# A change to a kernel

A Trainium2 kernel in raw Bass. Each change is traced through the code before it is run; then its result is given, and at the end why.

## The inputs

From the reference program:

~~~python
D_MODEL = 1024
BATCH = 1
SEQ = 256
DEPTH = 1
DEC_BATCH = 8
DEC_SEQ = 8
PAST_LEN = 2048
PAGE_SIZE = 128
M_HEADS = 4
M_V = (2 * D_MODEL) // M_HEADS
M_QK = M_V // 2
M_QK_W = M_HEADS * M_QK
M_V_W = M_HEADS * M_V
S_INNER = 2 * D_MODEL
S_HEADDIM = 64
S_HEADS = S_INNER // S_HEADDIM
S_GROUPS = 4
S_HPG = S_HEADS // S_GROUPS
S_STATE = 128
S_CONV_CH = S_INNER + 2 * S_GROUPS * S_STATE
CONV_W = 4
D_FF = 2816
CHUNK = 128
EPS = 1e-6
N_MOD = 9
SPLITS = (M_QK_W, M_QK_W, M_V_W, M_V_W, M_HEADS, M_HEADS, S_INNER, S_CONV_CH, S_HEADS, D_MODEL, D_MODEL)
IN_W = 2 * M_QK_W + 2 * M_V_W + 2 * M_HEADS + S_INNER + S_CONV_CH + S_HEADS + 2 * D_MODEL
kernel_name = 'hybrid_mlstm_ssd_macaron_adaln_step'
~~~

The reference program's inputs, by name, type and shape:

~~~text
x_prompt: float32 [1, 256, 1024]
x_sample: float32 [8, 8, 1024]
c_prompt: float32 [1, 1024]
c_sample: float32 [8, 1024]
state_mlstm_C: float32 [1, 8, 4, 256, 512]
state_mlstm_n: float32 [1, 8, 4, 256]
state_mlstm_m: float32 [1, 8, 4]
state_mlstm_conv: float32 [1, 8, 3, 2048]
state_ssm: float32 [1, 8, 32, 64, 128]
state_ssm_conv: float32 [1, 8, 3, 3072]
ada_w: float32 [1, 1024, 9216]
ada_b: float32 [1, 9216]
norm_ff1: float32 [1, 1024]
ff1_w1: float32 [1, 1024, 2816]
ff1_w3: float32 [1, 1024, 2816]
ff1_w2: float32 [1, 2816, 1024]
norm_mix: float32 [1, 1024]
w_in: float32 [1, 1024, 13352]
m_conv_w: float32 [1, 4, 2048]
m_conv_b: float32 [1, 2048]
m_if_b: float32 [1, 8]
m_head_g: float32 [1, 2048]
w_pa: float32 [1, 2048, 1024]
s_conv_w: float32 [1, 4, 3072]
s_conv_b: float32 [1, 3072]
s_dt_bias: float32 [1, 32]
s_A_log: float32 [1, 32]
s_D: float32 [1, 32]
s_norm_g: float32 [1, 2048]
w_pb: float32 [1, 2048, 1024]
w_out: float32 [1, 1024, 1024]
norm_ff2: float32 [1, 1024]
ff2_w1: float32 [1, 1024, 2816]
ff2_w3: float32 [1, 1024, 2816]
ff2_w2: float32 [1, 2816, 1024]
final_norm: float32 [1024]
~~~

## The kernel

This version passes the check below. Parts that the changes do not touch are left out, as marked.

~~~python
import concourse.bass as bass
from concourse import mybir
from contextlib import ExitStack
FP32 = mybir.dt.float32
F32R = mybir.dt.float32r
ACT = mybir.ActivationFunctionType
ALU = mybir.AluOpType
AX = mybir.AxisListType
D = 1024
TP, SB, ST = 256, 8, 8
TS = SB * ST
T = TP + TS
KD = D // 128
DFF = 2816
KF = DFF // 128
NSEQ = 1 + SB
NMOD = 9
# ... lines 18 to 26 left out
SLOTS = 4
# ... lines 28 to 31 left out
SAMPLE_ORDER = (0, 4, 1, 5, 2, 6, 3, 7)
IN_OFF = {"q": 0, "k": 1024, "v": 2048, "mo": 4096, "if": 6144, "z": 6152, "xbc": 8200, "dt": 11272, "ga": 11304, "gb": 12328}
ADA_HEAD = (4, 5, 6, 7, 0, 1, 2, 3)
# ... lines 35 to 49 stand in the diff
PA_ORDER = (0, 2, 4, 6, 1, 3, 5, 7) + tuple(range(8, 16))
PART_ORDER = (0, 2, 4, 1, 3, 5) + tuple(range(6, 16))
STEP_SLOTS = (1, 2, 4, 5)
# ... lines 53 to 55 left out
XBC_FIRST = tuple(range(16, 24)) + tuple(range(4))
PHASE_UNITS = ((("xbc", 4), ("ga", 0)), (("xbc", 8), ("z", 0)), (("xbc", 12), ("z", 4)), (("gb", 0), ("z", 8)))
TAIL_UNITS = (("z", 12), ("ga", 4), ("gb", 4))
def ada_place(p):
    return ADA_HEAD.index(p) if p < len(ADA_HEAD) else len(ADA_HEAD) + (p - len(ADA_HEAD)) // 2
# ... lines 61 to 64 left out
def high_at(norm, kc):
    return ROWS_BEFORE[norm] + HIGH_AT[norm][kc]
# ... lines 67 to 70 left out
        self.name, self.q, self.kc, self.split = name, q, kc, split
        self.own, self.part = divmod(q, parts)
        self.parts, self.opens, self.closes = parts, self.part == 0, self.part == parts - 1
        self.rows = range(self.part * kc, (self.part + 1) * kc)
class Stream:
# ... lines 76 to 83 left out
    def __init__(self, order):
        self.units, self.panels, self.split_units, self.at = [], [], [], {}
        panel_at, bank_at = {}, {}
        bank, uses = 3, [0] * 4
        self.left_by, slot_of, panels_in, kept = {}, {}, [[] for _ in range(SLOTS)], False
        for name, q in order:
            tiles, parts, kc, per_panel, split = self.SHAPES[name]
            u = Unit(name, q, tiles, parts, kc, split)
            u.n, u.done = len(self.units), len(self.units) + 1
            u.j, u.new_panel = q % per_panel, q % per_panel == 0
            if u.new_panel:
                panel_at[name, q // per_panel] = len(self.panels)
                self.panels.append([])
            u.panel = panel_at[name, q // per_panel]
            self.panels[u.panel].append(u)
            if u.new_panel:
                if (name, q) == KEPT_FROM:
                    self.kept_slot = min(range(SLOTS), key=lambda s: panels_in[s][-1])
# ... lines 102 to 110 stand in the diff
            u.width, u.chunks = (256, kc) if parts == 1 else (128, kc * per_panel)
            if split:
                u.split_no = len(self.split_units)
                self.split_units.append(u)
# ... lines 115 to 123 left out
            u.uses_after = tuple(uses)
# ... lines 125 to 128 left out
    def range(self, first, last):
        return self.units[self.at[first].n:self.at[last].n + 1]
# ... lines 131 to 160 left out
class Chain:
    def __init__(self, eng, sem):
        self.eng, self.sem, self.n = eng, sem, 0
    def link(self, ins):
        self.inc(ins)
        self.settle()
    def inc(self, ins):
        ins.then_inc(self.sem, 1)
        self.n = self.n + 1
    def settle(self):
        self.eng.wait_ge(self.sem, self.n)
def build(nc, io, out):
    st = Stream(unit_order())
    units = st.units
    ctx = ExitStack()
    with ctx:
        def sb(name, shape, dtype=FP32):
            return ctx.enter_context(nc.sbuf_tensor(name, shape, dtype))
        def sem(name):
            return ctx.enter_context(nc.semaphore(name))
        ident = sb("ident", [128, 128])
# ... lines 182 to 198 left out
        mod = sb("mod", [128, NMOD * KD, NSEQ])
        gain = sb("gain", [128, KD, NSEQ])
# ... lines 201 to 209 left out
        x_t = sb("x_t", [128, KD, T])
        u_hi, u_lo = (sb(n, [128, KD, T], F32R) for n in ("u_hi", "u_lo"))
# ... lines 212 to 218 left out
        rs = sb("rs", [128, T])
# ... lines 220 to 259 left out
        def part(off, *shape):
            n = 1
            for s in shape:
                n *= s
            used[0] = max(used[0], off + n)
            assert off + n <= ARENA, off + n
            v = arena[:, off:off + n]
            if len(shape) == 2:
                v = v.rearrange("p (a b) -> p a b", b=shape[1])
            if len(shape) == 3:
                v = v.rearrange("p (a b c) -> p a b c", b=shape[1], c=shape[2])
            return v
# ... lines 272 to 276 left out
        kp = [[rounded(f"kp{g}_{h}", (zone1, zone2)[g][h] + 1024, DK) for h in range(MH)] for g in range(2)]
        vp = [[rounded(f"vp{g}_{h}", zone2[h] + 512 * g, DV) for h in range(MH)] for g in range(2)]
        kpm = [rounded(f"kpm{r}", 4096 + 256 * r, DK) for r in range(4)]
        cum_rows = rounded("cum_rows", 14592, 448)
        gate_hi = rounded("gate_hi", 19712, KD * 40)[:, :].rearrange("p (k g) -> p k g", g=40)
        gate_lo = rounded("gate_lo", 20032, KD * 40)[:, :].rearrange("p (k g) -> p k g", g=40)
# ... lines 283 to 296 stand in the diff
        xw = part(3072, 2, T)
        qk_t = part(0, 16, T)
        kw = [part(zone3[h], 2, DK) for h in range(MH)]
# ... lines 300 to 307 left out
        acc_q = part(21760, 8, TS)
# ... lines 309 to 339 left out
        banks = [ctx.enter_context(nc.psum_tensor(f"bank{b}", [128, 512], FP32)) for b in range(4)]
        aux4 = ctx.enter_context(nc.psum_tensor("aux4", [128, 4, 512], FP32))
        aux = [aux4[:, b, :] for b in range(4)]
        slot_in = [sem(f"slot_in{s}") for s in range(SLOTS)]
        unit_done = sem("unit_done")
        bank_free = [sem(f"bank_free{b}") for b in range(4)]
        names = """c_in x_in packs_in late_in idents_made front_turned front_read old_sent4 old_sent5 x_turned x_read
            hist_turned hist_read mod_turned mod_read hi_done lo_done sq_ready sumsq_done root_ready inverse_ready u_hi_ready u_lo_ready res_done
# ... lines 348 to 352 left out
            lastx_mm lastx_read decx_ready spread_in spread_mm hd_read grown_read cb_bc w_exp w_ready y_mm y_read xw_ready
            ph_mm ph_copied hmask_ready ht_mm ht_read up_mm up_done yi_mm yi_read yi_tr yi_add gsq_ready gss_done
            grs_ready rr_ready rr_mm gnorm_high gate_open gnorm_done sq_summed xr_ready us_ready yw_ready y_turned y_first y_done y_done_v rowsum_done y_out small_made rows_rooted pad_zero merged act_chain dve_chain pool_chain shift_mm early_put early_made gain_made""".split()
# ... lines 356 to 362 stand in the diff
        tail_sent = [sem(f"tail_sent{h}") for h in range(2)]
        prompt_sent = sem("prompt_sent")
# ... lines 365 to 370 left out
        def gained_at(n, kc):
            return ROWS_BEFORE[n] - KD + kc + 1 if n else kc // 2 + 1
# ... lines 373 to 384 left out
        def panel_source(u):
            name, p = u.name, u.q // len(st.panels[u.panel])
            if name in ("up1", "up2"):
                which = ("ff1_" if name == "up1" else "ff2_") + ("w1" if p % 2 == 0 else "w3")
                return io[which][0].rearrange("(k p) n -> p k n", p=128)[:, :, (p // 2) * 256:(p // 2 + 1) * 256]
            if name in ("down1", "down2"):
                w2 = io["ff1_w2" if name == "down1" else "ff2_w2"][0].rearrange("(e k p) n -> e p k n", p=128, e=2)
                return w2[p % 2][:, :, (p // 2) * 128:(p // 2 + 1) * 128]
            if name == "ada":
                return io["ada_w"][0].rearrange("(k p) n -> p k n", p=128)[:, :, p * 256:(p + 1) * 256]
            if name in ("pa", "pb"):
                return io["w_" + name][0].rearrange("(k p) n -> p k n", p=128)[:, :, p * 128:(p + 1) * 128]
            if name == "out":
                return io["w_out"][0].rearrange("(k p) n -> p k n", p=128)[:, :, p * 256:(p + 1) * 256]
            off = IN_OFF["q" if name == "qk" else name] + p * 256
            return io["w_in"][0].rearrange("(k p) n -> p k n", p=128)[:, :, off:off + 256]
# ... lines 401 to 432 left out
        def turned_head(h, j):
            return aux[j] if h == MH - 1 else banks[2 + h % 2]
# ... lines 435 to 444 left out
        def phase_units(gr):
            return [st.at[name, q] for name, q in phase_order(PHASE_UNITS[gr])]
# ... lines 447 to 453 stand in the diff
            return w[:, :, u.j * 128:(u.j + 1) * 128] if u.parts == 1 else w[:, u.j * u.kc:(u.j + 1) * u.kc, :]
        def bank_of(u):
            return banks[u.bank][:, 0:T]
# ... lines 457 to 460 left out
        def _(sp_):
            sp_.dma_start(c_rows[0:1, :], io["c_prompt"]).then_inc(S["c_in"], 16)
            sp_.dma_start(c_rows[1:9, :], io["c_sample"]).then_inc(S["c_in"], 16)
            sp_.dma_start(x_rows[:, 0:2, :], io["x_prompt"][0].rearrange("(c p) d -> p c d", p=128)).then_inc(S["x_in"], 16)
            sp_.dma_start(x_rows[0:64, 2, :], io["x_sample"].rearrange("b t d -> (b t) d")).then_inc(S["x_in"], 16)
            def late_parameters():
# ... lines 467 to 478 left out
                with nc.allow_non_contiguous_dma(reason="a few parameter columns"):
                    for dst, src in rows:
                        sp_.dma_start(dst, src).then_inc(S["late_in"], 16)
            def late_packs():
                rows = [
# ... lines 484 to 489 left out
                    (pk[96:112, 1, :], io["s_norm_g"][0].rearrange("(r p) -> r p", p=128)),
                    (pk[0:24, 2, :], io["s_conv_b"][0].rearrange("(r p) -> r p", p=128)),
                    (pk[24:120, 2, :], io["s_conv_w"][0].rearrange("w (r p) -> (w r) p", p=128)),
                ]
                with nc.allow_non_contiguous_dma(reason="a few parameter columns"):
                    for dst, src in rows:
                        sp_.dma_start(dst, src).then_inc(S["packs_in"], 16)
            def load(u):
                left = st.slot_left_by(u)
                if left is not None and left.split:
                    sp_.wait_ge(S["lo_done"], left.split_no + 1)
                elif left is not None:
                    sp_.wait_ge(unit_done, left.done)
                if left is not None and (left.name, left.q) in (("qk", 1), ("up2", 1)):
# ... lines 504 to 510 stand in the diff
                    sp_.wait_ge(S["qk_mm"], MH)
                    sp_.wait_ge(S["q_ready"], 1)
                for k in (2 * j, 2 * j + 1):
                    n = step_of(h, k)
                    use, r = divmod(n, C_BUFFERS)
                    if use:
                        sp_.wait_ge(old_out[r], old_out_base[r] + 16 * use)
                    elif r == 4:
                        sp_.wait_ge(S["lo_done"], st.kept_left[-1].split_no + 1)
                    sp_.dma_start(cbuf(r), c_of(io["state_mlstm_C"], SAMPLE_ORDER[k], h)).then_inc(old_in[r], 16)
            steps = [(st.at[HEAD_UNITS[h][i]].n, h, j) for h in range(MH) for j, i in enumerate(STEP_SLOTS)]
            def state_loads(n):
                gr, j = divmod(n, 4)
                r = n % 4
                sp_.wait_ge(state_out[r], 16 * old_uses[r] + 32 * gr)
                for s in range(2):
                    sp_.dma_start(four(state_of(n, s)), h_of(io["state_ssm"], j + 4 * s, gr)).then_inc(state_in[r], 16)
            states_before = {("xbc", 2): (0, 1, 2, 3), ("z", 2): (4, 5), ("z", 4): (6,), ("xbc", 12): (7,), ("z", 6): (8, 9),
                             ("gb", 0): (10,), ("gb", 2): (11,), ("z", 10): (12, 13), ("z", 12): (14,), ("z", 14): (15,)}
            for u in [st.at[name, q] for name, q in FRONT_LOADS] + units[len(FRONT):]:
                if not u.new_panel:
                    continue
                if (u.name, u.q) == ("xbc", 2):
                    sp_.wait_ge(unit_done, st.at["pa", 2 * KD - 1].done)
# ... lines 535 to 538 left out
                if (u.name, u.q) == ("pa", 4):
                    for r in range(4, C_BUFFERS):
                        sp_.wait_ge(old_out[r], old_out_base[r] + 16 * old_uses[r])
                load(u)
                if (u.name, u.q) == ("qk", 10):
                    sp_.wait_ge(S["xr_ready"], TILES_BEFORE[1] + KD)
                    sp_.wait_ge(S["early_made"], early_at(1, 3))
                    for h in range(MH):
                        sp_.dma_start(key_rows[32 * h:32 * h + 8, :], io["state_mlstm_n"][0, :, h, :]).then_inc(S["late_in"], 16)
# ... lines 548 to 551 left out
            for signal, count, c, half in (("y_done_v", 1, 0, 0), ("y_done", 1, 0, 1), ("y_done_v", 2, 1, 1),
                                           ("y_done", 2, 2, 1), ("y_done_v", 3, 2, 0), ("y_done", 3, 1, 0)):
                sp_.wait_ge(S[signal], count)
                cols = slice(half * 512, (half + 1) * 512)
                if c < 2:
                    sp_.dma_start(out["y_p"][0, c * 128:(c + 1) * 128, cols], y_rows[:, c, cols]).then_inc(S["y_out"], 16)
                else:
                    sp_.dma_start(out["y_s"].rearrange("b t d -> (b t) d")[:, cols], y_rows[0:64, 2, cols]).then_inc(S["y_out"], 16)
            sp_.wait_ge(S["y_out"], 6 * 16)
        @block.gpsimd
        def _(pool):
# ... lines 563 to 599 left out
            def first_samples():
                for pair in range(4):
                    k = slice(2 * pair, 2 * pair + 2)
# ... lines 603 to 618 stand in the diff
                    nc.gpsimd.tensor_tensor(sequences(xg_s[n][:, kc, :]), sequences(x_t[:, kc, TP:T]),
                                            gain[:, kc, 1:NSEQ].unsqueeze(2).to_broadcast([128, SB, ST]), ALU.mult).then_inc(S["us_ready"], 1)
                    if 1 <= kc < KD - 1:
# ... lines 622 to 627 left out
            def normed_samples(n, shift):
                pool.wait_ge(S["inverse_ready"], inverse_at(n, 0))
                pool.wait_ge(S["u_lo_ready"], gained_at(n, KD - 1))
                ch.link(nc.gpsimd.tensor_tensor(xg_s[n][:, :, :], xg_s[n][:, :, :], rs[:, None, TP:T].to_broadcast([128, KD, TS]), ALU.mult))
                nc.gpsimd.tensor_tensor(u_t[:, :, TP:T].rearrange("p k (b t) -> p k b t", t=ST), xg_s[n][:, :, :].rearrange("p k (b t) -> p k b t", t=ST),
# ... lines 633 to 647 stand in the diff
                c = place(u)
                first = 0 if u.name == "qk" else 16
                r, tile = (c - first) % depth, u.own + first
# ... lines 651 to 667 left out
            pool.wait_ge(unit_done, st.at["down1", 2 * KD - 1].done)
# ... lines 669 to 727 left out
            pool.wait_ge(unit_done, st.at["pa", 2 * KD - 1].done)
# ... lines 729 to 774 left out
            for r in range(4):
                pool.wait_ge(state_out[r], 16 * old_uses[r] + 32 * SG)
            sum_of_squares(3)
        @block.tensor
        def _(pe):
            def turn(dst, src, rows):
                return nc.tensor.transpose(dst, src, ident[0:rows, 0:rows])
            def mm(dst, lhs, rhs, first=True, last=True):
                return nc.tensor.matmul(dst, lhs, rhs, start=first, stop=last)
            def early_high(u, first, end):
# ... lines 785 to 787 left out
                for kc in range(first, end):
                    pe.wait_ge(S["u_hi_ready"], gained_at(0, kc))
                    mm(bank_of(u), w_hi[u.split_no % 2][:, kc, :], first_hi[:, kc, :], kc == 0, False)
            def early_low(u, first, end, closes=False):
                for kc in range(first, end):
                    pe.wait_ge(S["u_lo_ready"], gained_at(0, kc))
                    ins = mm(bank_of(u), w_hi[u.split_no % 2][:, kc, :], first_lo[:, kc, :], False, closes and kc == KD - 1)
                if closes:
                    ins.then_inc(unit_done, 1)
            def early_rest(u, first, end, closes=False):
# ... lines 798 to 800 left out
                if closes:
                    ins.then_inc(unit_done, 1)
            def front_shift():
                pe.wait_ge(S["mod_read"], len(ADA_HEAD))
# ... lines 805 to 814 left out
            def dense(u, high=u_hi, low=u_lo, late=None, inner=None, behind=1):
# ... lines 816 to 819 left out
                if late is not None:
# ... lines 821 to 830 left out
                    mm(bank, w_lo[r][:, KD - 1, :], high[:, KD - 1, :], False, True).then_inc(unit_done, 1)
# ... lines 832 to 840 left out
                pe.wait_ge(S["lo_done"], u.split_no + 1)
                for kc, row in enumerate(u.rows):
                    ins = mm(bank, w_lo[r][:, kc, :], high[:, row, :], False, row == u.parts * u.kc - 1)
# ... lines 844 to 850 stand in the diff
                    g = kc % 4
                    ins = mm(banks[u.bank][32 * g:32 * g + 32, 0:256], c_t[:, NSEQ * kc:NSEQ * kc + 32], w[:, kc, :], kc < 4, kc >= 4)
                ins.then_inc(unit_done, 1)
            def ada_pair(first, second):
                for u in (first, second):
                    pe.wait_ge(slot_in[u.slot], u.arrivals)
                if second.uses:
                    pe.wait_ge(bank_free[second.bank], second.uses)
                for kc in range(KD):
                    for g in range(4):
                        u = (first, second)[g // 2]
                        ins = mm(banks[u.bank][32 * g:32 * g + 32, 0:128], c_t[:, NSEQ * kc:NSEQ * kc + 32],
                                 panel_dst(u)[:, kc, g % 2 * 128:(g % 2 + 1) * 128], kc == 0, kc == KD - 1)
                        if kc == KD - 1 and g % 2:
                            ins.then_inc(unit_done, 1)
            def shift_rows(n, shift, u):
                pe.wait_ge(slot_in[u.slot], u.arrivals)
                pe.wait_ge(S["mod_read"], panels_read(4 * shift + 8))
# ... lines 869 to 880 left out
            def dense_early(u, n):
# ... lines 882 to 885 left out
                for kc in range(KD - 1):
                    pe.wait_ge(S["u_hi_ready"], gained_at(n, kc))
                    mm(bank, w_hi[r][:, kc, :], high[:, kc, :], kc == 0, False)
                for kc in range(KD - 1):
                    pe.wait_ge(S["u_lo_ready"], gained_at(n, kc))
# ... lines 891 to 898 left out
                pe.wait_ge(S["u_hi_ready"], gained_at(n, kc))
                mm(bank, w_hi[r][:, kc, :], high[:, kc, :], False, False)
                mm(bank, w_lo[r][:, kc, :], high[:, kc, :], False, False)
                pe.wait_ge(S["u_lo_ready"], gained_at(n, kc))
                mm(bank, w_hi[r][:, kc, :], low[:, kc, :], False, True).then_inc(unit_done, 1)
            def normed_units(us, n, inner=None):
                for i, u in enumerate(us):
# ... lines 906 to 908 left out
                    for kc in range(KD):
                        pe.wait_ge(S["u_hi_ready"], high_at(n, kc))
# ... lines 911 to 917 left out
                for i, u in enumerate(us):
                    for kc in range(KD):
                        pe.wait_ge(S["u_lo_ready"], low_at(n, kc))
                        ins = mm(bank_of(u), w_hi[u.split_no % 2][:, kc, :], u_lo[:, kc, :], False, i == 0 and kc == KD - 1)
                    if i == 0:
                        ins.then_inc(unit_done, 1)
# ... lines 924 to 927 left out
                ins.then_inc(unit_done, 1)
# ... lines 929 to 932 left out
            def mod_columns(u):
                p = ada_place(u.q)
                r = p % 2
                pe.wait_ge(bank_free[u.bank], u.freed)
                if p >= 2:
                    pe.wait_ge(S["mod_read"], p - 1)
                for j in range(1 if second_of_pair(u.name, u.q) else 2):
                    ins = turn(aux[2 + r][:, j * 128:(j + 1) * 128], mod_row[r][:, j * 128:(j + 1) * 128], 128)
                ins.then_inc(S["mod_turned"], 1)
# ... lines 942 to 947 left out
            def turn_x(kc):
                b = aux[kc % 2]
                if kc == 0:
                    pe.wait_ge(S["x_in"], 32)
                elif kc >= 2:
                    pe.wait_ge(S["x_read"], kc - 1)
# ... lines 954 to 960 stand in the diff
            ins.then_inc(S["front_turned"], 1)
            pe.wait_ge(S["packs_in"], 32)
# ... lines 963 to 984 stand in the diff
                early_high(u, 6, KD)
                early_rest(u, 6, KD)
                early_low(u, 6, KD, True)
            for p in range(2):
                ada(shifts[p])
                early_high(early[2 + p], 0, KD)
                mod_columns(shifts[p])
                early_low(early[2 + p], 0, KD)
                early_rest(early[2 + p], 0, KD, True)
# ... lines 994 to 1000 stand in the diff
                    for m in range(4):
                        ins = turn(aux[1][:, 96 * m:96 * m + 96], mh_rows[0:96, m * 128:(m + 1) * 128], 96)
# ... lines 1003 to 1012 left out
                if q == 22:
# ... lines 1014 to 1017 left out
                    turn(aux[1][:, 216:336], pk[0:120, 2, :], 120).then_inc(S["hist_turned"], 1)
            pending = []
            def panel(u, pending):
# ... lines 1021 to 1066 left out
            for u in st.of("qk"):
# ... lines 1068 to 1076 left out
                if u.q == 4:
                    pe.wait_ge(S["gate_lin"], 1)
                    pe.wait_ge(S["mod_read"], panels_read(ADA_LAST_DOWN + 1))
# ... lines 1080 to 1358 left out
            def prompt_states(gr):
                pe.wait_ge(S["xw_ready"], gr + 1)
                pe.wait_ge(S["grown_read"], gr + 1)
                for j in range(4):
                    c = slice(j * 128, (j + 1) * 128)
                    mm(aux[2][:, c], xd[:, 0, c], bt[:, 0, :], True, False)
                    ins = mm(aux[2][:, c], xd[:, 1, c], bt[:, 1, :], False, True)
# ... lines 1366 to 1372 stand in the diff
                    else:
                        pe.wait_ge(S["ht_read"], 2 * n - 1 + s)
                    for k in range(4):
# ... lines 1376 to 1499 left out
        def _(act):
            ch = Chain(act, S["act_chain"])
            def copy(dst, src, scale=1.0):
                return nc.scalar.activation(dst, src, ACT.Copy, scale=scale)
            highs = [0]
            def high_ahead(u, last=units[-1]):
                done = sum(1 for v in units[:u.n + 1] if v.split)
                while highs[0] < min(done + AHEAD, len(st.split_units)):
# ... lines 1508 to 1510 left out
                    act.wait_ge(slot_in[v.slot], v.arrivals)
                    if v.split_no >= 2:
                        act.wait_ge(unit_done, st.split_units[v.split_no - 2].done)
                    nc.scalar.activation(w_hi[v.split_no % 2][:, 0:v.kc, :], panel_part(v), ACT.Copy).then_inc(S["hi_done"], 1)
                    highs[0] += 1
            def ada_row(u):
                p = ada_place(u.q)
                if u.q >= len(ADA_HEAD):
                    if not second_of_pair(u.name, u.q):
                        return
                    act.wait_ge(unit_done, u.done)
                    act.wait_ge(S["mod_turned"], p - 1)
                    copy(mod_row[p % 2][:, 0:128], banks[u.bank][:, 0:128]).then_inc(bank_free[u.bank], 1)
                    return
                act.wait_ge(unit_done, u.done)
                if p >= 2:
                    act.wait_ge(S["mod_turned"], p - 1)
                copy(mod_row[p % 2][:, :], banks[u.bank][:, 0:256]).then_inc(bank_free[u.bank], 1)
            def square(n, kc):
                act.wait_ge(S["res_done"], (n - 1) * KD + kc + 1)
                nc.scalar.activation(sq[:, kc, :], x_t[:, kc, :], ACT.Square).then_inc(S["sq_ready"], 1)
            def load_root():
                nc.scalar.activation(warm[:, 0:1], eps_col[:, 0:1], ACT.Sqrt).then_inc(S["act_chain"], 1)
                ch.n += 1
            def root(n):
                act.wait_ge(S["sumsq_done"], n + 1)
                nc.scalar.activation(rs[:, :], aux[0][:, 0:T], ACT.Sqrt, bias=eps_col[:, 0:1], scale=1.0 / D).then_inc(S["root_ready"], 1)
            def tile_high(n, shift, kc):
                act.wait_ge(S["xr_ready"], TILES_BEFORE[n] + kc + 1)
                nc.scalar.activation(u_hi[:, kc, 0:TP], u_t[:, kc, 0:TP], ACT.Identity, bias=mod[:, shift * KD + kc, 0:1]).then_inc(S["u_hi_ready"], 1)
            def first_gained_high(pair):
                act.wait_ge(S["gain_made"], pair + 1)
                for kc in range(2 * pair, 2 * pair + 2):
                    nc.scalar.activation(first_hi[:, kc, 0:TP], x_t[:, kc, 0:TP], ACT.Copy, scale=gain[:, kc, 0:1])
                k = slice(2 * pair, 2 * pair + 2)
# ... lines 1546 to 1559 stand in the diff
                copy(gained_hi[n][:, kc, TP:T], xg_s[n][:, kc, :]).then_inc(S["u_hi_ready"], 1)
            def early_shifted(n, u):
                act.wait_ge(S["early_made"], early_at(n, 2 + u.q))
                shift = bias_cols[:, u.q, 0:1]
                if u.name == "qk":
                    row = pad[:, u.q, HIST:HIST + TP]
                    nc.scalar.activation(row, row, ACT.Identity, bias=shift).then_inc(S["early_put"], 1)
                    return
                nc.scalar.activation(ff_a[:, u.q, 0:TP], ff_a[:, u.q, 0:TP], ACT.Silu, bias=shift)
# ... lines 1569 to 1572 left out
            def gap(n, shift, name):
                us = [st.at[name, q] for q in range(4)]
# ... lines 1575 to 1578 left out
                act.wait_ge(S["us_ready"], samples_at(n, KD))
                copy(u_hi[:, :, TP:T], u_t[:, :, TP:T]).then_inc(S["u_hi_ready"], 1)
# ... lines 1581 to 1583 left out
                high_ahead(us[2])
                early_shifted(n, us[0])
                early_shifted(n, us[1])
            with nc.allow_non_contiguous_dma(reason="a few parameter columns"):
                for dst, src in (
                    (pk[0:72, 0, :], io["ada_b"][0].rearrange("(r p) -> r p", p=128)),
                    (pk[72:80, 0, :], io["norm_ff1"][0].rearrange("(r p) -> r p", p=128)),
                ):
                    act.dma_start(dst, src).then_inc(S["packs_in"], 16)
            act.wait_ge(S["c_in"], 32)
            nc.scalar.activation(c_rows[0:9, :], c_rows[0:9, :], ACT.Silu).then_inc(S["front_read"], 1)
            act.wait_ge(S["front_turned"], 1)
            copy(c_t[:, 0:72], aux[1][:, 0:72]).then_inc(S["front_read"], 1)
# ... lines 1597 to 1611 stand in the diff
            first_gained_high(3)
            high_ahead(early[1], early[3])
            for pair in range(4):
                ada_row(st.at["ada", pair])
# ... lines 1616 to 1621 left out
            for q in range(2):
                nc.scalar.activation(ff_a[:, q, 0:TP], ff_a[:, q, 0:TP], ACT.Silu, bias=bias_cols[:, q, 0:1])
            nc.scalar.activation(ff_a[:, 0:2, TP:T], ff_a[:, 0:2, TP:T], ACT.Silu).then_inc(S["early_put"], 1)
            def up(u, before):
# ... lines 1626 to 1629 left out
                act.wait_ge(unit_done, u.done)
# ... lines 1631 to 1669 left out
            def conv(u, padded, depth):
# ... lines 1671 to 1673 left out
                act.wait_ge(unit_done, u.done)
# ... lines 1675 to 1680 left out
                copy(padded[:, r, HIST + TP:].rearrange("p (b w) -> p b w", w=HIST + ST)[:, :, HIST:],
                     sequences(banks[b][:, TP:T])).then_inc(bank_free[b], 1)
# ... lines 1683 to 1689 left out
            def gate_exps():
                act.wait_ge(S["gates_made"], 1)
                nc.scalar.activation(soft_e[:, :], soft_a[:, :], ACT.Exp, scale=-1.0).then_inc(S["sp_exp"], 1)
            def gate_logs():
                act.wait_ge(S["sp_exp"], 1)
                nc.scalar.activation(soft_l[:, :], soft_e[:, :], ACT.Ln, bias=1.0).then_inc(S["sp_exp"], 1)
            def row_exponents():
# ... lines 1697 to 1702 left out
                nc.scalar.activation(w_q[:, :, :], aux[2][:, 64:320].rearrange("p (h t) -> p h t", t=TS), ACT.Exp).then_inc(S["rows_exp"], 1)
# ... lines 1704 to 1721 left out
            def v_row(u):
                act.wait_ge(unit_done, u.done)
# ... lines 1724 to 1944 left out
            for gr in range(SG):
                us = phase_units(gr)
# ... lines 1947 to 2056 left out
            nc.scalar.activation(rs_t[0:64, 2:3], aux[3][0:64, 2:3], ACT.Sqrt, bias=eps_col[0:64, 0:1], scale=1.0 / D).then_inc(S["root_ready"], 1)
            act.wait_ge(S["y_turned"], KD)
            act.wait_ge(S["rows_rooted"], 1)
            copy(y_rows[:, 0, 512:1024], aux[0][:, :], scale=rs_t[:, 0:1]).then_inc(S["y_done"], 1)
            copy(y_rows[0:64, 2, 512:1024], aux[2][0:64, :], scale=rs_t[0:64, 2:3]).then_inc(S["y_done"], 1)
            act.wait_ge(S["y_first"], 2)
            copy(y_rows[:, 1, 0:512], y_rows[:, 1, 0:512], scale=rs_t[:, 1:2]).then_inc(S["y_done"], 1)
        @block.vector
        def _(dve):
# ... lines 2066 to 2074 left out
            def low_ahead(u, last=units[-1]):
                done = sum(1 for v in units[:u.n + 1] if v.split)
# ... lines 2077 to 2085 left out
            def mod_add(u):
                p, r = u.q, ada_place(u.q) % 2
                dve.wait_ge(S["mod_turned"], ada_place(p) + 1)
                if second_of_pair(u.name, p):
                    V.tensor_tensor(mod[:, 2 * p - 2:2 * p + 2, :], aux[2 + r][:, 0:128].rearrange("p (g s) -> p g s", g=4)[:, :, 0:NSEQ],
                                    par[:, 2 * p - 2:2 * p + 2].unsqueeze(2).to_broadcast([128, 4, NSEQ]), ALU.add).then_inc(S["mod_read"], 1)
# ... lines 2092 to 2094 left out
                V.tensor_tensor(m, m, par[:, 2 * p:2 * p + 2].unsqueeze(2).to_broadcast([128, 2, NSEQ]), ALU.add).then_inc(S["mod_read"], 1)
            def new_gain(scale, norm_col):
                g = par[:, norm_col:norm_col + KD].unsqueeze(2).to_broadcast([128, KD, NSEQ])
                dve.wait_ge(S["mod_read"], panels_read(4 * scale + 4))
                ch.link(V.scalar_tensor_tensor(out=gain[:, :, :], in0=mod_of(scale), scalar=1.0, in1=g, op0=ALU.add, op1=ALU.mult))
            def inverse_root(n):
                dve.wait_ge(S["root_ready"], n + 1)
                V.reciprocal(rs[:, :], rs[:, :]).then_inc(S["inverse_ready"], 1)
                dve.wait_ge(S["inverse_ready"], n + 1)
            def normed(first, end):
                for kc in range(first, end):
                    V.scalar_tensor_tensor(out=u_t[:, kc, 0:TP], in0=x_t[:, kc, 0:TP], scalar=gain[:, kc, 0:1], in1=rs[:, 0:TP],
                                           op0=ALU.mult, op1=ALU.mult).then_inc(S["xr_ready"], 1)
            def tiles_low(n, shift, first, end):
                for kc in range(first, end):
                    dve.wait_ge(S["xr_ready"], TILES_BEFORE[n] + kc + 1)
                    dve.wait_ge(S["u_hi_ready"], high_at(n, kc))
                    V.scalar_tensor_tensor(out=u_lo[:, kc, 0:TP], in0=u_t[:, kc, 0:TP], scalar=mod[:, shift * KD + kc, 0:1],
                                           in1=u_hi[:, kc, 0:TP].bitcast(FP32), op0=ALU.add, op1=ALU.subtract).then_inc(S["u_lo_ready"], 1)
            def samples_low(n, first, end):
                k = slice(first, end)
                dve.wait_ge(S["u_hi_ready"], high_at(n, first))
                V.tensor_tensor(u_lo[:, k, TP:T], u_t[:, k, TP:T], u_hi[:, k, TP:T].bitcast(FP32), ALU.subtract).then_inc(S["u_lo_ready"], 1)
            def halves(high, low, c, src, signal):
                hi, lo = high[:, c:c + 1, :], low[:, c:c + 1, :]
                ch.link(V.tensor_copy(hi, src))
                V.tensor_tensor(lo, src, hi.bitcast(FP32), ALU.subtract).then_inc(S[signal], 1)
            def up(u):
# ... lines 2123 to 2130 left out
                dve.wait_ge(unit_done, u.done)
                a = one(ff_a, t % 4)
                V.tensor_tensor(a, bank_of(u).unsqueeze(1), a, ALU.mult).then_inc(bank_free[u.bank], 1)
                dve.wait_ge(bank_free[u.bank], u.freed)
                halves(ff_hi, ff_lo, t, a, "h_split")
            def residual(u, count0):
# ... lines 2137 to 2139 left out
                dve.wait_ge(unit_done, u.done)
                x1, x2 = x_t[:, kc, 0:TP], x_t[:, kc, TP:T]
                ch.inc(V.scalar_tensor_tensor(out=x1, in0=banks[b][:, 0:TP], scalar=half_g[:, kc, 0:1], in1=x1, op0=ALU.mult, op1=ALU.add))
                V.tensor_tensor(sequences(res_tmp[:, r, :]), sequences(banks[b][:, TP:T]),
                                half_g[:, kc, 1:NSEQ].unsqueeze(2).to_broadcast([128, SB, ST]), ALU.mult).then_inc(bank_free[b], 1)
# ... lines 2145 to 2147 left out
            def gained_low(n, kc):
                dve.wait_ge(S["u_hi_ready"], gained_at(n, kc))
# ... lines 2150 to 2152 left out
                V.tensor_tensor(lo[:, kc, TP:T], xg_s[n][:, kc, :], hi[:, kc, TP:T].bitcast(FP32), ALU.subtract).then_inc(S["u_lo_ready"], 1)
            def new_half_g(gate_mod, factor):
                dve.wait_ge(S["mod_read"], panels_read(4 * gate_mod + 4))
# ... lines 2156 to 2159 left out
            for kc in range(KD):
                dve.wait_ge(S["x_turned"], kc + 1)
                V.tensor_copy(x_t[:, kc, :], aux[kc % 2][:, 0:T]).then_inc(S["x_read"], 1)
            dve.wait_ge(S["front_read"], 3)
            def first_gain(pair):
                mod_add(st.at["ada", 4 + pair])
                k = slice(2 * pair, 2 * pair + 2)
                dve.wait_ge(S["mod_read"], pair + 1)
                g = par[:, 72 + 2 * pair:74 + 2 * pair].unsqueeze(2).to_broadcast([128, 2, NSEQ])
                V.scalar_tensor_tensor(out=gain[:, k, :], in0=mod_of(1)[:, k, :], scalar=1.0, in1=g, op0=ALU.add, op1=ALU.mult).then_inc(S["gain_made"], 1)
            def first_gained_low(pair):
                k = slice(2 * pair, 2 * pair + 2)
                dve.wait_ge(S["gain_made"], pair + 1)
                dve.wait_ge(S["u_hi_ready"], gained_at(0, 2 * pair))
                for kc in range(2 * pair, 2 * pair + 2):
                    ch.inc(V.scalar_tensor_tensor(out=first_lo[:, kc, 0:TP], in0=x_t[:, kc, 0:TP], scalar=gain[:, kc, 0:1],
# ... lines 2176 to 2184 stand in the diff
            early = [st.at["up1", q] for q in range(FRONT_EARLY)]
            first_gain(0)
            dve.wait_ge(S["x_read"], KD)
            first_gained_low(0)
# ... lines 2189 to 2212 stand in the diff
            V.tensor_copy(bias_cols[:, :, :], aux[1][:, 256:384].rearrange("p (g s) -> p g s", g=4)[:, :, 0:NSEQ]).then_inc(S["early_made"], 1)
            dve.wait_ge(S["early_made"], 1)
            for u in early:
                dve.wait_ge(bank_free[u.bank], u.freed)
            samples = ff_a[:, :, TP:T].rearrange("p q (b t) -> p q b t", t=ST)
            V.tensor_tensor(samples, samples, bias_cols[:, :, 1:NSEQ].unsqueeze(3).to_broadcast([128, 4, SB, ST]), ALU.add).then_inc(S["early_made"], 1)
# ... lines 2219 to 2226 left out
            def panel(u, pending):
# ... lines 2228 to 2260 left out
            def early_scaled(n, u):
                dve.wait_ge(unit_done, u.done)
# ... lines 2263 to 2268 left out
                V.tensor_tensor(samples, sequences(x[:, TP:T]), sequences(rs[:, TP:T]), ALU.mult).then_inc(bank_free[u.bank], 1)
                dve.wait_ge(bank_free[u.bank], u.freed)
                V.tensor_tensor(samples, samples, bias_cols[:, u.q, 1:NSEQ].unsqueeze(2).to_broadcast([128, SB, ST]), ALU.add).then_inc(S["early_made"], 1)
            def gap_norm(n, shift, name):
                us = [st.at[name, q] for q in range(4)]
# ... lines 2274 to 2276 left out
                V.tensor_reduce(bias_cols[:, 0:2, :], aux[1][:, 256:512].rearrange("p (j g s) -> p j s g", j=2, g=4)[:, :, 0:NSEQ, :], AX.X, ALU.add).then_inc(S["early_made"], 1)
                dve.wait_ge(S["root_ready"], n + 1)
                V.reciprocal(rs[:, TP:T], rs[:, TP:T]).then_inc(S["inverse_ready"], 1)
                V.reciprocal(rs[:, 0:TP], rs[:, 0:TP]).then_inc(S["inverse_ready"], 1)
                dve.wait_ge(S["inverse_ready"], inverse_at(n, 1))
# ... lines 2282 to 2821 left out
~~~

## The check

Each version is built for the chip and then run in the instruction-level simulator with its race detector on. The run must end, and the outputs must be finite and agree with the reference within bounds. A version can fail by a data race, a semaphore race, a deadlock, NaN or inf, wrong values, a read of memory that it has not written, or a refusal by the build. The simulator fills memory that was never written with NaN and refuses most reads of bytes that still belong to an earlier tile.

## Change 1, to the kernel above

~~~diff
--- before.py
+++ after.py
@@ -35,15 +35,16 @@
 FRONT = (("ada", 4), ("ada", 5), ("ada", 6), ("ada", 7), ("up1", 0), ("up1", 1), ("ada", 0), ("up1", 2), ("ada", 1), ("up1", 3), ("ada", 2), ("ada", 3))
 FRONT_EARLY = 4
 FRONT_LOADS = (("ada", 4), ("ada", 5), ("ada", 6), ("up1", 0), ("ada", 7), ("up1", 2), ("ada", 0), ("ada", 1), ("ada", 2), ("ada", 3))
+FRONT_HOME = {4: 0, 5: 1, 6: 2, 7: 3, 2: 0, 3: 1}
 BESIDE_EARLY = FRONT_LOADS[5:] + (("up1", 4), ("up1", 6))
 ADA_AFTER_UP = {q: (8 + 2 * i, 9 + 2 * i) for i, q in enumerate((9, 13, 17, 21, 25, 29, 33, 37, 41))}
 ADA_AFTER_DOWN = {3: (26, 27), 7: (28, 29), 11: (30, 31)}
 ADA_AFTER_UP2 = {9: (32, 33), 21: (34, 35)}
 ADA_LAST_DOWN = 31
-HIGH_AT = ((1, 1, 2, 2, 3, 3, 4, 4), (3, 3, 4, 5, 6, 7, 8, 9), (3, 3, 4, 5, 6, 7, 8, 9))
-LOW_AT = ((1, 1, 2, 2, 3, 3, 4, 4), tuple(range(2, 10)), tuple(range(2, 10)))
-ROWS_BEFORE = (4, 16, 33)
-TILES_BEFORE = (0, 4, 12)
+HIGH_AT = ((3, 3, 6, 6, 9, 9, 12, 12), (3, 3, 4, 5, 6, 7, 8, 9), (3, 3, 4, 5, 6, 7, 8, 9))
+LOW_AT = ((2, 3, 5, 6, 8, 9, 11, 12), tuple(range(2, 10)), tuple(range(2, 10)))
+ROWS_BEFORE = (4, 24, 41)
+TILES_BEFORE = (0, 8, 16)
 ROW_UNITS = (("v", 0), ("v", 1), ("v", 2), ("v", 3), ("mo", 0), ("mo", 1))
 HEAD_UNITS = tuple(tuple([("v", 4 * h + 4 + i) for i in range(4)] + [("mo", 2 * h + 2), ("mo", 2 * h + 3)]) for h in range(MH - 1)) + \
     (tuple(("mo", 8 + i) for i in range(8)),)
@@ -102,9 +103,12 @@
                     self.kept_left, kept = self.panels[panels_in[self.kept_slot][-1]], True
                 held = [slot_of[panel_at["up1", p]][0] for p in range(2) if (name, q) in BESIDE_EARLY and panel_at.get(("up1", p)) in slot_of]
                 slot = min((s for s in range(SLOTS) if not (kept and s == self.kept_slot) and s not in held), key=lambda s: panels_in[s][-1] if panels_in[s] else s - SLOTS)
-                self.left_by[u.panel] = panels_in[slot][-1] if panels_in[slot] else None
-                panels_in[slot].append(u.panel)
-                slot_of[u.panel] = slot, 16 * len(panels_in[slot])
+                if name == "ada" and q in FRONT_HOME:
+                    self.left_by[u.panel], slot_of[u.panel] = None, (None, 16 if q >= 4 else 32)
+                else:
+                    self.left_by[u.panel] = panels_in[slot][-1] if panels_in[slot] else None
+                    panels_in[slot].append(u.panel)
+                    slot_of[u.panel] = slot, 16 * len(panels_in[slot])
                 if (name, q) == KEPT_TO:
                     kept = False
             u.slot, u.arrivals = slot_of[u.panel]
@@ -283,14 +287,15 @@
         sb("arena_kept", [128, ARENA])
         mh_rows = part(0, 512)
         sh_rows = part(2048, 768)
-        pk = part(3072, 3, 128)
+        front_panel = [part(off, 2048) for off in (512, 2560, 12160, 14208)]
+        pk = part(4608, 3, 128)
         x_rows = part(5504, 3, D)
         c_rows = part(8576, D)
         n_rows = part(512, 128)
         ff_a = part(19200, 4, T)
         sq = part(20480, KD, T)
         u_t = part(20480, KD, T)
-        xg_s = [part(1024, KD, TS), part(19200, KD, TS), part(10240, KD, TS)]
+        xg_s = [part(0, KD, TS), part(19200, KD, TS), part(10240, KD, TS)]
         bias_row = part(23552, 256)
         mod_row = [part(23040 + 256 * r, 256) for r in range(2)]
         y_rows = part(0, 3, D)
@@ -356,7 +361,7 @@
         S = {n: sem(n) for n in names}
         state_in = [sem(f"state_in{h}") for h in range(MH)]
         state_out = [sem(f"state_out{h}") for h in range(MH)]
-        old_in, old_in_base = state_in + [S["c_in"], S["x_in"]], (0, 0, 0, 0, 32, 32)
+        old_in, old_in_base = state_in + [S["c_in"], S["x_in"]], (32, 32, 16, 16, 32, 32)
         old_out, old_out_base = state_out + [S["old_sent4"], S["old_sent5"]], (0,) * C_BUFFERS
         old_uses = [len(range(r, MH * SB, C_BUFFERS)) for r in range(C_BUFFERS)]
         small_out = sem("small_out")
@@ -447,7 +452,11 @@
         def tail_units():
             return [st.at[name, q] for name, q in four_each(TAIL_UNITS)]
         gate_no = {u.n: i for i, u in enumerate(u for u in units if u.name in ("ga", "z"))}
+        def home(u):
+            return state_in[FRONT_HOME[u.q]] if u.slot is None else slot_in[u.slot]
         def panel_dst(u):
+            if u.slot is None:
+                return front_panel[FRONT_HOME[u.q]].rearrange("p (k n) -> p k n", n=u.width)
             return ring[u.slot][:, 0:u.chunks * u.width].rearrange("p (k n) -> p k n", n=u.width)
         def panel_part(u):
             w = panel_dst(u)
@@ -504,7 +513,9 @@
                     sp_.wait_ge(S["shift_mm"], shift_at(1 if left.name == "qk" else 2, 1))
                 if left is not None and (left.name, left.q) in (("up1", 1), ("up1", 3)):
                     sp_.wait_ge(S["shift_mm"], 1)
-                sp_.dma_start(panel_dst(u), panel_source(u)).then_inc(slot_in[u.slot], 16)
+                if u.name == "ada" and u.q in (2, 3):
+                    sp_.wait_ge(unit_done, st.at["ada", u.q + 2].done)
+                sp_.dma_start(panel_dst(u), panel_source(u)).then_inc(home(u), 16)
             def memory_loads(h, j):
                 if h == 0 and j == 0:
                     sp_.wait_ge(S["kt_mm"], 8)
@@ -603,16 +614,16 @@
                     pool.wait_ge(S["gain_made"], pair + 1)
                     nc.gpsimd.tensor_tensor(xg_s[0][:, k, :].rearrange("p k (b t) -> p k b t", t=ST), x_t[:, k, TP:T].rearrange("p k (b t) -> p k b t", t=ST),
                                             gain[:, k, 1:NSEQ].unsqueeze(3).to_broadcast([128, 2, SB, ST]), ALU.mult).then_inc(S["us_ready"], 1)
-            def first_scaled(pair):
-                k = slice(2 * pair, 2 * pair + 2)
-                nc.gpsimd.tensor_tensor(u_t[:, k, :], x_t[:, k, :], rs[:, None, :].to_broadcast([128, 2, T]), ALU.mult).then_inc(S["xr_ready"], 1)
-            def first_shifted(pair):
-                k = slice(2 * pair, 2 * pair + 2)
-                us = u_t[:, k, TP:T].rearrange("p k (b t) -> p k b t", t=ST)
-                pool.wait_ge(S["xr_ready"], pair + 1)
-                ch.link(nc.gpsimd.tensor_tensor(us, us, gain[:, k, 1:NSEQ].unsqueeze(3).to_broadcast([128, 2, SB, ST]), ALU.mult))
-                pool.wait_ge(S["mod_read"], 5 + pair)
-                nc.gpsimd.tensor_tensor(us, us, mod[:, k, 1:NSEQ].unsqueeze(3).to_broadcast([128, 2, SB, ST]), ALU.add).then_inc(S["us_ready"], 1)
+            def first_shifted():
+                pool.wait_ge(S["inverse_ready"], 1)
+                for half in range(2):
+                    k = slice(4 * half, 4 * half + 4)
+                    ch.link(nc.gpsimd.tensor_tensor(u_t[:, k, TP:T], xg_s[0][:, k, :], rs[:, None, TP:T].to_broadcast([128, 4, TS]), ALU.mult))
+                for pair in range(4):
+                    k = slice(2 * pair, 2 * pair + 2)
+                    us = u_t[:, k, TP:T].rearrange("p k (b t) -> p k b t", t=ST)
+                    pool.wait_ge(S["mod_read"], 5 + pair)
+                    nc.gpsimd.tensor_tensor(us, us, mod[:, k, 1:NSEQ].unsqueeze(3).to_broadcast([128, 2, SB, ST]), ALU.add).then_inc(S["us_ready"], 1)
             def gained_samples(n):
                 for kc in range(KD):
                     pool.wait_ge(S["res_done"], before_gap(n, kc))
@@ -633,15 +644,8 @@
                                         mod[:, shift * KD:(shift + 1) * KD, 1:NSEQ].unsqueeze(3).to_broadcast([128, KD, SB, ST]), ALU.add).then_inc(S["us_ready"], 1)
             sum_of_squares(0)
             first_samples()
-            pool.wait_ge(S["inverse_ready"], 1)
-            first_scaled(0)
-            first_scaled(1)
-            first_shifted(0)
-            first_scaled(2)
-            first_shifted(1)
-            first_scaled(3)
-            first_shifted(2)
-            first_shifted(3)
+            pool.wait_ge(S["us_ready"], 4)
+            first_shifted()
             gained_samples(1)
             normed_samples(1, 3)
             def conv_side(u, padded, depth):
@@ -844,7 +848,7 @@
                 ins.then_inc(unit_done, 1)
             def ada(u):
                 w = panel_dst(u)
-                pe.wait_ge(slot_in[u.slot], u.arrivals)
+                pe.wait_ge(home(u), u.arrivals)
                 if u.uses:
                     pe.wait_ge(bank_free[u.bank], u.uses)
                 for kc in range(KD):
@@ -954,7 +958,11 @@
                 turn(b[:, 0:128], x_rows[:, 0, kc * 128:(kc + 1) * 128], 128)
                 turn(b[:, 128:256], x_rows[:, 1, kc * 128:(kc + 1) * 128], 128)
                 turn(b[:, 256:320], x_rows[0:64, 2, kc * 128:(kc + 1) * 128], 64).then_inc(S["x_turned"], 1)
+            def spin(n):
+                for _ in range(n):
+                    mm(banks[3][:, 0:128], ident[:, :], ident[:, :])
             pe.wait_ge(S["idents_made"], 1)
+            spin(6)
             pe.wait_ge(S["front_read"], 1)
             for kc in range(KD):
                 ins = turn(aux[1][:, NSEQ * kc:NSEQ * kc + NSEQ], c_rows[0:9, kc * 128:(kc + 1) * 128], 9)
@@ -963,22 +971,24 @@
             turn(aux[2][:, 256:336], pk[0:80, 0, :], 80).then_inc(S["front_turned"], 1)
             pe.wait_ge(S["front_read"], 2)
             pe.wait_ge(S["small_made"], 2)
+            spin(10)
             for kc in range(KD):
                 turn_x(kc)
             scales, shifts = [st.at["ada", 4 + p] for p in range(4)], [st.at["ada", p] for p in range(4)]
             early = [st.at["up1", q] for q in range(FRONT_EARLY)]
             for p in range(3):
-                ada(scales[p])
                 if p == 2:
                     sum_squares_most(0)
                     sum_squares_last(0)
+                ada(scales[p])
                 mod_columns(scales[p])
+            spin(8)
             early_high(early[0], 0, 6)
             early_low(early[0], 0, 6)
             ada(scales[3])
             early_rest(early[0], 0, 6)
+            mod_columns(scales[3])
             early_high(early[1], 0, 6)
-            mod_columns(scales[3])
             early_low(early[1], 0, 6)
             early_rest(early[1], 0, 6)
             for u in early[0:2]:
@@ -994,7 +1004,9 @@
             for p in range(2, 4):
                 ada(shifts[p])
                 mod_columns(shifts[p])
+                spin((6, 4)[p - 2])
             front_shift()
+            spin(4)
             def late_transposes(q):
                 if q == 13:
                     pe.wait_ge(S["late_in"], 10 * 16)
@@ -1366,7 +1378,7 @@
                 ins.then_inc(S["ph_mm"], 1)
             def turn_states(gr, j):
                 n = 4 * gr + j
-                pe.wait_ge(state_in[n % 4], 16 * old_uses[n % 4] + 32 * (gr + 1))
+                pe.wait_ge(state_in[n % 4], old_in_base[n % 4] + 16 * old_uses[n % 4] + 32 * (gr + 1))
                 for s in range(2):
                     if j == 0:
                         pe.wait_ge(S["w_exp"], 8 * gr + 7 + s)
@@ -1546,14 +1558,12 @@
                 act.wait_ge(S["us_ready"], pair + 1)
                 copy(first_hi[:, k, TP:T], xg_s[0][:, k, :]).then_inc(S["u_hi_ready"], 1)
             def first_norm_high(pair):
-                act.wait_ge(S["xr_ready"], pair + 1)
                 act.wait_ge(S["mod_read"], 5 + pair)
                 for kc in range(2 * pair, 2 * pair + 2):
-                    ch.inc(nc.scalar.activation(u_t[:, kc, 0:TP], u_t[:, kc, 0:TP], ACT.Identity, bias=mod[:, kc, 0:1], scale=gain[:, kc, 0:1]))
+                    tile_high(0, 0, kc)
                 k = slice(2 * pair, 2 * pair + 2)
                 act.wait_ge(S["us_ready"], 5 + pair)
-                ch.settle()
-                copy(u_hi[:, k, :], u_t[:, k, :]).then_inc(S["u_hi_ready"], 1)
+                copy(u_hi[:, k, TP:T], u_t[:, k, TP:T]).then_inc(S["u_hi_ready"], 1)
             def gained_high(n, kc):
                 nc.scalar.activation(gained_hi[n][:, kc, 0:TP], x_t[:, kc, 0:TP], ACT.Copy, scale=gain[:, kc, 0:1])
                 act.wait_ge(S["us_ready"], samples_at(n, kc))
@@ -1597,15 +1607,15 @@
             act.wait_ge(S["front_turned"], 2)
             copy(par[:, 0:80], aux[2][:, 256:336]).then_inc(S["front_read"], 1)
             act.wait_ge(S["small_made"], 1)
+            load_root()
             for kc in range(KD):
                 act.wait_ge(S["x_read"], kc + 1)
                 nc.scalar.activation(sq[:, kc, :], x_t[:, kc, :], ACT.Square).then_inc(S["sq_ready"], 1)
             early = [st.at["up1", q] for q in range(FRONT_EARLY)]
             for pair in range(3):
+                if pair == 2:
+                    root(0)
                 ada_row(st.at["ada", 4 + pair])
-                if pair == 2:
-                    load_root()
-                    root(0)
                 first_gained_high(pair)
             high_ahead(st.at["ada", 7], early[1])
             ada_row(st.at["ada", 7])
@@ -2176,9 +2186,8 @@
                                                   in1=first_hi[:, kc, 0:TP].bitcast(FP32), op0=ALU.mult, op1=ALU.subtract))
                 V.tensor_tensor(first_lo[:, k, TP:T], xg_s[0][:, k, :], first_hi[:, k, TP:T].bitcast(FP32), ALU.subtract).then_inc(S["u_lo_ready"], 1)
             def first_norm_low(pair):
-                k = slice(2 * pair, 2 * pair + 2)
-                dve.wait_ge(S["u_hi_ready"], high_at(0, 2 * pair))
-                V.tensor_tensor(u_lo[:, k, :], u_t[:, k, :], u_hi[:, k, :].bitcast(FP32), ALU.subtract).then_inc(S["u_lo_ready"], 1)
+                samples_low(0, 2 * pair, 2 * pair + 2)
+                tiles_low(0, 0, 2 * pair, 2 * pair + 2)
             def first_scaled(u):
                 dve.wait_ge(unit_done, u.done)
                 V.tensor_tensor(ff_a[:, u.q, :], bank_of(u), rs[:, :], ALU.mult).then_inc(bank_free[u.bank], 1)
@@ -2189,24 +2198,29 @@
             first_gain(1)
             first_gained_low(1)
             first_gain(2)
+            inverse_root(0)
             first_gained_low(2)
             low_ahead(st.at["ada", 7], early[1])
             first_gain(3)
+            normed(0, 2)
             first_gained_low(3)
-            inverse_root(0)
             low_ahead(early[0], early[2])
+            normed(2, 4)
             first_scaled(early[0])
             first_scaled(early[1])
             mod_add(st.at["ada", 0])
+            first_norm_low(0)
             low_ahead(early[1], early[3])
-            first_norm_low(0)
+            normed(4, 6)
             mod_add(st.at["ada", 1])
+            first_norm_low(1)
+            normed(6, 8)
             first_scaled(early[2])
-            first_norm_low(1)
             mod_add(st.at["ada", 2])
+            first_norm_low(2)
             first_scaled(early[3])
-            first_norm_low(2)
             mod_add(st.at["ada", 3])
+            dve.wait_ge(S["mod_read"], len(ADA_HEAD))
             first_norm_low(3)
             low_ahead(early[2])
             dve.wait_ge(S["shift_mm"], 2)
~~~

### Trace

**Step 1, the hunks.**
- Constants: `FRONT_HOME` is new. `HIGH_AT[0]`, `LOW_AT[0]`, `ROWS_BEFORE` and `TILES_BEFORE` are recounted.
- `Stream`: `ada` 2 to 7 get slot `None` and arrivals of 16 or 32.
- Arena: four `front_panel` parts are added; `pk` and `xg_s[0]` move.
- `old_in_base` becomes (32, 32, 16, 16, 32, 32).
- `home` is added and `panel_dst` is extended. `load` waits for `ada` 4 or 5 before `ada` 2 or 3.
- Pool: `first_scaled` is removed and `first_shifted` starts from `xg_s[0]`.
- PE: `spin` writes `banks[3][:, 0:128]` at five places; the sum of squares and `mod_columns(scales[3])` move.
- `turn_states` adds the base to its wait.
- ACT: `first_norm_high` uses `tile_high`; `load_root` and `root` move earlier.
- DVE: `normed` is interleaved, `first_norm_low` is split and `inverse_root(0)` moves.

**Step 2, home semaphores.** `ada` 4 raises `state_in[0]` to 16 and `ada` 2 raises it to 32. `state_in[1]` does the same with `ada` 5 and 3; indices 2 and 3 stop at 16. Can the second load meet the wait for 16? SP first runs `sp_.wait_ge(unit_done, st.at["ada", u.q + 2].done)`, and PE passes its wait before that product. The base totals 32, 32, 16, 16 match, and `turn_states` adds them. Some other use of `state_in` lies in left-out lines.

**Step 3, panel space.** An ada panel is 8 x 256 = 2048 floats. The parts are 512..2560, 2560..4608, 12160..14208 and 14208..16256. `pk` is 4608..4992, `x_rows` is 5504..8576 and `c_rows` is 8576..9600, so these are disjoint. `xg_s[0]` is 0..512, ending at panel 0. The places of `first_hi` and `first_lo` are left out.

**Step 4, late rows.** `mh_rows` (0..512) now shares bytes with `xg_s[0]`, and `sh_rows` (2048..2816) with panels 0 and 1. Can their DMAs land early? Ring slots now go up1 0 to 0, ada 0 to 1, up1 2 to 2, ada 1 to 3. up1 4 then takes slot 1, up1 6 slot 3 and up1 8 slot 0. That last load leaves (`up1`, 1) and so waits `shift_mm` 1. `front_shift` waits `mod_read` 8, which DVE reaches after `first_norm_low(2)`, and that needs `us_ready` 7, after Pool's last read of `xg_s[0]`. Late rows issued after up1 8 are therefore safe. The line that issues them is left out, so this stays a small risk.

**Step 5, counts.** In norm 0, ACT raises `u_hi_ready` three times per pair: two tiles and one sample copy. After the first 4, pair 0 ends at 7 = 4 + 3, a middle pair 2 at 13 = 4 + 9 and pair 3 at 16. With eight gained rows that is 24, and 17 more is 41. DVE raises `u_lo_ready` for samples, then tile, tile: 1, 2, 3, then 4, 5, 6, up to 10, 11, 12. `LOW_AT` has 2, 3, 5, 6, 8, 9, 11, 12. `xr_ready` gets 8 from `normed`, giving 8 and then 16. All agree.

**Step 6, `u_t` over `sq`.** DVE now writes `u_t` from offset 20480 where `sq` lies. `inverse_root(0)` stands before `normed(0, 2)`; it waits `root_ready`, which waits `sumsq_done`. Pool's sample writes wait `inverse_ready` 1 and are linked before the in-place shifts. `tile_high` waits `xr_ready` kc + 1, and `mod_read` 5 + pair covers its bias. `samples_low` waits the third increment of the pair, which follows the Pool add through `us_ready` 5 + pair. These paths are ordered.

**Step 7, moved root.** Does the early `root(0)` close a cycle? PE sums the squares before `ada(scales[2])`, needing ACT's squares and Pool's `sum_of_squares`, both earlier on their queues. `ada_row` 6 then follows the root, and DVE's `first_gain(2)` follows that. No cycle appears. `load_root` reads `eps_col` right after `small_made` 1; which increment covers `eps_col` is left out.

**Step 8, `spin` at the front.** Each spin is a start/stop fp32 product of `ident` after `idents_made`. The numbering starts with `bank, uses = 3, [0] * 4`; the advancing lines are left out. A start at 3 fits a counter stepped before use, so the first unit lands in bank 0. Then ada 4, 5, 6, 7 have banks 0, 1, 2, 3; up1 0 and 1 have 0 and 1; ada 0 has 2; up1 2 has 3; ada 1 has 0; up1 3 has 1; ada 2 has 2; ada 3 has 3. `spin(6)` and `spin(10)` come before any unit. `spin(8)` comes before `ada(scales[3])` first fills bank 3. These three are harmless.

**Step 9, `spin` after ada 2.** PE order is ada 0, up1 2, ada 1, up1 3, then `ada(shifts[2])`, `mod_columns(shifts[2])`, `spin(6)`. Has DVE read up1 2 out of bank 3 by then? `mod_columns` waits bank 2 free and `mod_read >= p - 1`; with `ada_place(2)` = 6 that is 5. The fifth increment is `mod_add(st.at["ada", 0])`. The DVE read is `first_scaled(early[2])`, standing later, after `low_ahead`, `normed(4, 6)`, `mod_add` of ada 1, `first_norm_low(1)` and `normed(6, 8)`. Even an ACT row that had waited for `mod_read` 6 would stop short of it.

up1 3 waits for bank 1 and ada 2 for bank 2, neither being bank 3. The wait on up1 2's `bank_free[3]` first appears in `ada(shifts[3])`, one trip after the spin. So six start/stop writes hit columns 0..127 of bank 3 while DVE's read of columns 0..319 is unordered. The Trainium skill's PSUM page says a TensorE write and a VectorE read of one bank and quadrant must be guarded by semaphore; PE queue order does not guard the reader.

**Step 10, the assumption.** If the counter were used before stepping, up1 2 would have bank 2 and bank 3 would hold ada 1, freed before its `mod_columns`. Then `spin(6)` would be safe. The initial 3 makes that reading less natural.

**Step 11, last spins.** `spin(4)` after ada 3 follows that unit's wait on `bank_free`, so bank 3 is read by then. The spin after `front_shift` meets no new occupant.

**Step 12, weighing.** Counts, home semaphores and the norm split hold. The one fault found is `spin(6)` against `first_scaled(early[2])` in bank 3, which nothing orders; possible wrong values would come behind it. The forecast is a data race, limited by the left-out bank lines.

Verdict before the run: it fails with a data race (chance of passing: 36 in 100).

### Result

The version failed with a data race.

~~~text
PsumBankConflict: PSUM bank conflict (core 0): PE WRITE(bank3) and the earlier DVE READ(bank3) both use PSUM bank 3, partitions 0-31, and nothing orders them: the earlier instruction is DVE instruction #62 and engine PE is only synchronized with DVE instructions through #56.
Prior Instruction I-13929 : DVE TensorTensor wait:S[unit_done]>=8 out=[dt.float32@arena_set+19840:[[24064, 128], [1, 320]]] in=[dt.float32@bank3_set:[[512, 128], [1, 320]], dt.float32@rs_set:[[320, 128], [1, 320]]] op=AluOpType.mult  update:S[bank_free3]++1
Current Instruction I-1692 :  PE Matmult out=[dt.float32@bank3_set:[[512, 128], [1, 128]]] in=[dt.float32@ident_set:[[128, 128], [1, 128]], dt.float32@ident_set:[[128, 128], [1, 128]]] start_tensor_calc=True stop_tensor_calc=True tile_size=(128, 128) tile_position=(0, 0) 
~~~

## Trying a fix

Step 9 found this: the PE write is `spin(6)`, and DVE #62, with `unit_done` 8 and output 19840 = 19200 + 2 x 320, is `first_scaled(early[2])`. PE knows DVE only through #56. The spin needs a bank already freed; its own unit's bank is one.

~~~diff
--- before.py
+++ after.py
@@ -959,7 +959,7 @@
                 turn(b[:, 128:256], x_rows[:, 1, kc * 128:(kc + 1) * 128], 128)
                 turn(b[:, 256:320], x_rows[0:64, 2, kc * 128:(kc + 1) * 128], 64).then_inc(S["x_turned"], 1)
-            def spin(n):
+            def spin(n, bank=3):
                 for _ in range(n):
-                    mm(banks[3][:, 0:128], ident[:, :], ident[:, :])
+                    mm(banks[bank][:, 0:128], ident[:, :], ident[:, :])
             pe.wait_ge(S["idents_made"], 1)
             spin(6)
@@ -1005,5 +1005,5 @@
                 ada(shifts[p])
                 mod_columns(shifts[p])
-                spin((6, 4)[p - 2])
+                spin((6, 4)[p - 2], shifts[p].bank)
             front_shift()
             spin(4)
~~~

`mod_columns(shifts[p])` waits for `bank_free` of that unit's bank just before the spin, so the product lands after the ACT copy. No later unit has entered the bank, likely bank 2 for ada 2 and bank 3 for ada 3. No count, space or wait changes, so no cycle can be added. The remaining risk is a second fault behind the first: late rows over `xg_s[0]`, or left-out users of `state_in`. A pass is more likely than not. Chance of passing: 76 in 100.

The patched version passed the check.

The run confirms that the named spin was the fault and that nothing behind it fails this check; the patched version was not run on a chip. It cures: the filler after ada 2 moves to a bank that ACT has emptied, with no wait added and no filler given up. The forecast's order rests on left-out lines that set `u.freed`. The last `spin(4)` stays in bank 3, after the wait for ada 3's row, and no other printed place needs mending.

## Why change 1 failed

The deciding rule, from the Trainium skill's PSUM page, is that two engines on one bank and quadrant need an order. Before the change, PE's next write to bank 3 was `ada(shifts[3])`, whose `bank_free` wait covered DVE's read; filler has no such wait. By that page a chip overlap raises `PSUM_COLLISION` and spoils reads, and a write finishing first would replace the unit's sums in columns 0 to 127 (not run).

The trace in hindsight. Step 9 decided it, and Step 8's bank numbering, which rested on left-out bank-advance lines, holds for up1 2: the message names its bank, so the alternative of Step 10 falls away. Step 9's waits for bank 1 by up1 3 rest partly on left-out lines. The late-row load order of Step 4 and the `eps_col` cover of Step 7 rested on left-out lines too; the patched version leaves both alone and passes, which supports them for the simulator.

To carry over. When filler matmuls are added to keep TensorE busy, check each insertion point for the last occupant of the bank they write, and for a wait by TensorE on that occupant's reader before the filler, not merely before the next real unit.
